# A change to a kernel

A Trainium2 kernel in Tile. Each change is traced through the code before it is run; then its result is given, and at the end why.

## The inputs

From the reference program:

~~~python
D_MODEL = 1024
BATCH = 1
SEQ = 2048
DEPTH = 1
DEC_BATCH = 8
DEC_SEQ = 4
PAST_LEN = 16384
PAGE_SIZE = 128
MIX_WIDTH = 2 * D_MODEL
SSD_WIDTH = MIX_WIDTH // 2
SSD_HEAD_DIM = 64
SSD_HEADS = SSD_WIDTH // SSD_HEAD_DIM
SSD_GROUPS = 2
SSD_STATE = 128
SSD_CONV_DIM = SSD_WIDTH + 2 * SSD_GROUPS * SSD_STATE
GDN_WIDTH = MIX_WIDTH - SSD_WIDTH
GDN_HEAD_DIM = 128
GDN_HEADS = GDN_WIDTH // GDN_HEAD_DIM
GDN_KEY_WIDTH = GDN_HEADS * GDN_HEAD_DIM
GDN_CONV_DIM = 2 * GDN_KEY_WIDTH + GDN_WIDTH
CONV_K = 4
CHUNK = 64
NORM_EPS = 1e-6
ADA_DIM = 3 * D_MODEL
IN_SIZES = (SSD_WIDTH, SSD_CONV_DIM, SSD_HEADS, GDN_WIDTH, GDN_CONV_DIM, GDN_HEADS, GDN_HEADS)
IN_DIM = sum(IN_SIZES)
kernel_name = "hymba_ssd_gdn_adaln_step"
_first_inputs = setup_inputs
_narrow_inputs = setup_inputs
~~~

The reference program's inputs, by name, type and shape:

~~~text
x_prompt: float32 [1, 2048, 1024]
x_sample: float32 [8, 4, 1024]
state_ssd_conv: float32 [1, 8, 3, 1536]
state_ssm: float32 [1, 8, 16, 64, 128]
state_gdn_conv: float32 [1, 8, 3, 3072]
state_gdn: float32 [1, 8, 8, 128, 128]
c_prompt: float32 [1, 1024]
c_sample: float32 [8, 1024]
norm_w: float32 [1, 1024]
w_ada: float32 [1, 1024, 3072]
b_ada: float32 [1, 3072]
w_in: float32 [1, 1024, 6688]
ssd_conv_w: float32 [1, 4, 1536]
ssd_conv_b: float32 [1, 1536]
ssd_dt_bias: float32 [1, 16]
ssd_a_log: float32 [1, 16]
ssd_d: float32 [1, 16]
ssd_norm_w: float32 [1, 1024]
gdn_conv_w: float32 [1, 4, 3072]
gdn_dt_bias: float32 [1, 8]
gdn_a_log: float32 [1, 8]
gdn_norm_w: float32 [1, 128]
w_out: float32 [1, 2048, 1024]
final_norm_w: float32 [1024]
~~~

## The kernel

This version passes the check below. Parts that the changes do not touch are left out, as marked.

~~~python
from contextlib import ExitStack, contextmanager
import concourse.bass as bass
import concourse.tile as tile
from concourse import mybir
from concourse._compat import with_exitstack
F32 = mybir.dt.float32
F32R = mybir.dt.float32r
AF = mybir.ActivationFunctionType
ALU = mybir.AluOpType
X = mybir.AxisListType.X
P = 128
DM = 1024
SEQ = 2048
KD = 8
T = 512
NPC = SEQ // T
NC = T // P
NS = 32
SP = 3
NB = 8
PK = 4
NH = 4
EPS = 1e-6
NT = 36
def _bc(ap, shape):
    while len(ap.shape) < len(shape):
        ap = ap.unsqueeze(len(ap.shape))
    return ap.to_broadcast(shape)
# ... lines 29 to 34 left out
):
# ... lines 36 to 38 left out
    def nm(t):
        cnt[0] += 1
        return f"{t}_{cnt[0]}"
    def mk(pool, shape, tag, dt=F32):
        return pool.tile(shape, dt, tag=tag, name=nm(tag))
    const = ctx.enter_context(tc.tile_pool(name="const", bufs=1))
    dram = ctx.enter_context(tc.tile_pool(name="dram", bufs=1, space=bass.MemoryType.DRAM))
    ph1 = ctx.enter_context(ExitStack())
    pools = {}
    def psum_pools(stack, sizes, **kw):
        for tag, n in sizes.items():
            pools[tag] = stack.enter_context(
                tc.tile_pool(name=nm("ps" + tag), bufs=n, space=bass.MemoryType.PSUM, **kw))
    psum_pools(ph1, dict(ip=3, bk=3, ch=1, o=1))
    def psum(tag):
        return pools[tag].tile([P, 512], F32, tag=tag, name=nm("p" + tag))
    mixd = dram.tile([SEQ + NS, 2 * DM], F32, name="mixd")
    gated = dram.tile([9, DM], F32, name="gated")
    zsd = dram.tile([NS, 2 * DM], F32, name="zsd")
    cs = const.tile([P, 360], F32, name="cs")
# ... lines 59 to 66 left out
    vec = const.tile([P, 220], F32, name="vec")
# ... lines 68 to 71 left out
    ct = const.tile([P, KD, 9], F32, name="ct")
    nc.sync.dma_start(ct[:], c_t)
    rw = const.tile([P, 64], F32, name="rw")
    nc.sync.dma_start(rw[:], rows.partition_broadcast(P))
    ones = const.tile([P, P], F32, name="ones")
    g.memset(ones[:], 1.0)
    mhalf = const.tile([P, 8], F32, name="mhalf")
    g.memset(mhalf[:], -0.5)
    def rsq(out, in_):
        n = in_.shape[0]
        g.tensor_tensor(out, in_, mhalf[0:n, 0:in_.shape[1]], ALU.pow)
    cw = const.tile([P, NT, 4], F32, name="cw")
    cb = const.tile([P, NT], F32, name="cb")
    v.tensor_scalar(cw[:], vec[:, 40:184].rearrange("p (t k) -> p t k", k=4), 0.5, None, ALU.mult)
    v.tensor_scalar(cb[:], vec[:, 184:220], 0.5, None, ALU.mult)
    gbias = rw[:, 0:24]
    dskip = rw[:, 48:64]
    nega = const.tile([P, 24], F32, name="nega")
    s.activation(nega[:], rw[:, 24:48], AF.Exp)
    v.tensor_scalar(nega[:], nega[:], -1.0, None, ALU.mult)
    mod = const.tile([P, KD, 9], F32, name="mod")
    s1 = const.tile([P, KD, 9], F32, name="s1")
    hw = ph1.enter_context(tc.tile_pool(name="hw", bufs=1))
    wp = ph1.enter_context(tc.tile_pool(name="wp", bufs=NH))
    xr = ph1.enter_context(tc.tile_pool(name="xr", bufs=3))
    keep = ph1.enter_context(tc.tile_pool(name="keep", bufs=1))
    b1 = ph1.enter_context(tc.tile_pool(name="b1", bufs=1))
    b2 = ph1.enter_context(tc.tile_pool(name="b2", bufs=2))
    pt2 = ph1.enter_context(tc.tile_pool(name="pt2", bufs=2))
    b4 = ph1.enter_context(tc.tile_pool(name="b4", bufs=5))
    trp = ph1.enter_context(tc.tile_pool(name="trp", bufs=4))
    cvp = ph1.enter_context(tc.tile_pool(name="cvp", bufs=6))
    events = []
    def at(tau, f):
        events.append((tau, len(events), f))
    marks = {}
    now = [0.0]
    def mark(e, ins):
        marks.setdefault(e, []).append((now[0], ins))
        return ins
    @contextmanager
    def hold(*engs, lag=0.0):
        with ExitStack() as st:
            for e in engs:
                old = [i for t, i in marks.get(e, ()) if t <= now[0] - lag]
                if old:
                    st.enter_context(tc.issue_after(old[-1].ins))
            yield
    th9 = keep.tile([P, KD, 9], F32, name="th9")
    sc = keep.tile([P, KD, 9], F32, name="sc")
# ... lines 122 to 124 left out
    ADA = ("kT", "vs", "qd", "kd", "A", "U")
# ... lines 126 to 141 left out
    def ada_shift(hb):
        ada_cols(hb, mod[:, hb * 4:hb * 4 + 4, :])
    def ada_scale(hb):
        ks = slice(hb * 4, hb * 4 + 4)
        ada_cols(2 + hb, s1[:, ks, :])
        v.scalar_tensor_tensor(s1[:, ks, :], s1[:, ks, :], 1.0, _bc(nw[:, ks], [P, 4, 9]), ALU.add, ALU.mult)
    def ada_gate(j):
        pa = []
        def part(k0):
# ... lines 151 to 156 left out
            if k0 == KD - 2:
                brow = mk(b2, [P, NC, P], "E")[:].rearrange("p c t -> p (c t)")[0:9]
                nc.sync.dma_start(brow, b_gate[j * 512:(j + 1) * 512].partition_broadcast(9))
                rowt = mk(trp, [P, T], "tr")[0:9]
                v.tensor_tensor(rowt, pa[0][0:9, :], brow, ALU.add)
                nc.sync.dma_start(gated[:, j * 512:(j + 1) * 512], rowt)
        return part
    hhi = hw.tile([P, KD, T + NS], F32R, name="hhi")
    hlo = hw.tile([P, KD, T + NS], F32R, name="hlo")
    wghi = keep.tile([P, KD, 32], F32R, name="wghi")
    wglo = keep.tile([P, KD, 32], F32R, name="wglo")
    halo = keep.tile([P, NT, 3], F32, name="halo")
    g.memset(halo[:], 0.0)
    sraw = dram.tile([P, NT, NS], F32, name="sraw")
    sg = keep.tile([P, 8, P], F32, name="sg")
    g.memset(sg[:], 0.0)
    hs = keep.tile([P, 2, 512], F32, name="hs")
    g.memset(hs[:], 0.0)
    dtx = keep.tile([P, 8, 64], F32, name="dtx")
    dt2 = keep.tile([P, 8, 64], F32, name="dt2")
    p1x = keep.tile([P, 8, 64], F32, name="p1x")
    p2x = keep.tile([P, 8, 64], F32, name="p2x")
    for t in (dtx, dt2, p1x, p2x):
        g.memset(t[:], 0.0)
    lid = keep.tile([P, 8, 32], F32, name="lid")
    lgt = mk(b1, [P, 8, 32], "tl")
    g.memset(lid[:], 1.0)
    g.memset(lgt[:], 1.0)
    for q in range(4):
        for t, base in ((lid, -q), (lgt, -q - 1)):
            tq = t[32 * q:32 * q + 32]
            g.affine_select(tq, tq, pattern=[[-4, 8], [1, 32]], compare_op=ALU.is_ge, fill=0.0, base=base,
                            channel_multiplier=0)
    g.tensor_tensor(lid[:], lid[:], lgt[:], ALU.subtract)
    def split(hi, lo, src):
        s.copy(hi, src)
        v.tensor_tensor(lo, src, hi, ALU.subtract)
    def rstd(ssq, n, scale):
        w = ssq.shape[1]
        m = mk(b2, [P, NC], "m1")[0:n, 0:w]
        v.tensor_scalar(m, ssq, scale, EPS, ALU.mult, ALU.add)
        r = mk(b2, [P, NC], "r1")[0:n, 0:w]
        rsq(r, m)
        return r
    def load_wg():
        wg = mk(xr, [P, T], "xin")[:, 0:KD * 32].rearrange("p (k c) -> p k c", k=KD)
        nc.sync.dma_start(wg, w_gate)
        split(wghi[:], wglo[:], wg)
    def row_stats(src, n, ss, pool, tag):
        sh = mk(b2, [P, 2], "ssq2")
        xs = []
        for i in range(2):
            xt = mk(pool, [P, T], tag)
            nc.sync.dma_start(xt[0:n], src[:, i * 512:(i + 1) * 512])
            jk = mk(b1, [P, 512], "xsq", mybir.dt.bfloat16)
            s.activation(jk[0:n], xt[0:n], AF.Square, accum_out=sh[0:n, i:i + 1])
            xs.append(xt)
        v.tensor_tensor(ss, sh[0:n, 0:1], sh[0:n, 1:2], ALU.add)
        return xs
    stats = {}
    def stat_tile(p, tt, pool, tag):
        if tt == 0:
            stats[p] = mk(b1, [P, NC], "xss")
        t0 = p * T + tt * P
        row_stats(x_p[t0:t0 + P], P, stats[p][:, tt:tt + 1], pool, tag)
    def stat_row(p):
        r = rstd(stats[p][:], P, 1.0 / DM)
        dg = mk(b2, [P, NC, P], "E")
        for c in range(NC):
            v.tensor_scalar(dg[:, c, :], ident, r[:, c:c + 1], None, ALU.mult)
        pr = psum("bk")
        pe.matmul(pr[:], ones[:], dg[:].rearrange("p c t -> p (c t)"), start=True, stop=True)
        rb = mk(b1, [P, T], "sq")
        s.copy(rb[:], pr[:])
        stats[p] = rb
    xks = {}
    def stat_first():
        pr = psum("bk")
        for k in range(KD):
            xks[k] = xk = (mk(cvp, [P, T], "cv") if k < 6 else mk(b1, [P, T], ("xD", "xdt")[k - 6]))[:]
            nc.sync.dma_start(xk, x_pT[:, k, 0:T])
            sq_ = mk(b2, [P, NC, P], "EL"[k % 2])[:].rearrange("p c t -> p (c t)")
            s.activation(sq_, xk, AF.Square)
            for c in range(NC):
                pe.matmul(pr[:, c:c + 1], sq_[:, c * P:(c + 1) * P], ones[:, 0:1], start=(k == 0 and c == 0),
                          stop=(k == KD - 1), skip_group_check=True)
        stats[0] = mk(b1, [P, NC], "xss")
        v.tensor_copy(stats[0][:], pr[:, 0:NC])
    def h_load(p, k):
        if p:
            xks[k] = mk(trp, [P, T], "tr")[:]
            nc.sync.dma_start(xks[k], x_pT[:, k, p * T:(p + 1) * T])
        (g if p and k < PK else v).tensor_tensor(xks[k], xks[k], stats[p][:], ALU.mult)
    def h_make(p, k):
        xk = xks.pop(k)
        s.activation(hhi[:, k, 0:T], xk, AF.Identity, bias=mod[:, k, 0:1], scale=s1[:, k, 0:1])
        v.tensor_scalar(xk, xk, s1[:, k, 0:1], mod[:, k, 0:1], ALU.mult, ALU.add)
        v.tensor_tensor(hlo[:, k, 0:T], xk, hhi[:, k, 0:T], ALU.subtract)
    def h_sample():
        ss = mk(b2, [P, 1], "ssq")[0:NS]
# ... lines 257 to 271 left out
    def gate_set(n, m, raw, tril, allones):
        def t(tag, w=24):
            return mk(b1, [P, w, m], f"g{m}_" + tag)[0:n]
# ... lines 275 to 292 left out
        v.tensor_tensor(e, e, ln, ALU.mult)
        sp = mk(b2 if m > 1 else const, [P, 24, m], f"g{m}_sp")[0:n]
        v.scalar_tensor_tensor(sp, u, 0.0, e, ALU.max, ALU.add)
        be = mk(b2 if m > 1 else const, [P, 8, m], f"g{m}_be")[0:n]
        s.activation(be, rt[:, 24:32, :], AF.Tanh, scale=0.5)
        v.tensor_scalar(be, be, 0.5, 0.5, ALU.mult, ALU.add)
# ... lines 299 to 305 left out
        pe.matmul(pc[0:n, 128:128 + w24], allones, agf, start=True, stop=True)
        gc = mk(b2 if m > 1 else const, [P, 24, m], f"g{m}_gc")[0:n]
        gcf = gc.rearrange("p h c -> p (h c)")
        v.tensor_copy(gcf, pc[0:n, 0:w24])
        ec = mk(b2 if m > 1 else const, [P, 24, m], f"g{m}_ec")[0:n]
        s.activation(ec, gc, AF.Exp)
        ed = mk(b2 if m > 1 else const, [P, 24, m], f"g{m}_ed")[0:n]
        edf = ed.rearrange("p h c -> p (h c)")
        v.tensor_tensor(edf, pc[0:n, 128:128 + w24], gcf, ALU.subtract)
        s.activation(ed, ed, AF.Exp)
        nec = mk(b2 if m > 1 else const, [P, 8, m], f"g{m}_nec")[0:n]
        v.tensor_scalar(nec, ec[:, 16:24, :], -1.0, None, ALU.mult)
        d = dict(n=n, m=m, sp=sp, be=be, gc=gc, ec=ec, ed=ed, nec=nec, ag=ag)
        if m > 1:
            et = mk(b2 if m > 1 else const, [P, 24, m], f"g{m}_et")[0:n]
            s.activation(et.rearrange("p h c -> p (h c)"), pc[0:n, 128:128 + w24], AF.Exp)
            d["et"] = et
# ... lines 323 to 327 left out
        rd = dram.tile([w24, n], F32, name=nm("rowsd"))
# ... lines 329 to 331 left out
    def gates(p):
        n = T + (NS if p == SP else 0)
        gr = mk(b1, [P, T], "sq")[0:32]
        grs = mk(b1, [P, NS], "grs")[0:32]
        nh = 2 if p == SP else 1
        w = n // nh
        for q in range(2):
            if q == 0 or p == SP:
                pg = psum("bk")
                i = 0
            c0 = q * w if p == SP else 0
            for k in (range(KD) if p == SP else range(q * 4, q * 4 + 4)):
                for a, b in ((wghi, hhi), (wghi, hlo), (wglo, hhi)):
                    pe.matmul(pg[0:32, 0:w], a[:, k, :], b[:, k, c0:c0 + w], start=(i == 0), stop=(i == 3 * KD - 1))
                    i += 1
            if i == 3 * KD:
                wq = min(w, T - c0)
                s.copy(gr[:, c0:c0 + wq], pg[0:32, 0:wq])
                if wq < w:
                    s.copy(grs, pg[0:32, wq:w])
            yield
        pt = psum("bk")
        for c in range(NC):
            pe.transpose(pt[:, c * 32:(c + 1) * 32], gr[:, c * P:(c + 1) * P], ident[0:32, 0:32])
        if p == SP:
            pe.transpose(pt[0:NS, 128:160], grs, ident[0:32, 0:32])
        raw = mk(b1, [P, NC + 1, 32], "g_raw")
        v.tensor_copy(raw[:, 0:NC], pt[:, 0:NC * 32].rearrange("p (c h) -> p c h", h=32))
        if p == SP:
            v.tensor_copy(raw[0:NS, NC, :], pt[0:NS, 128:160])
        state["raw"] = raw
        for d in gate_set(P, NC, raw[:, 0:NC, :], tri, ones[:]):
            if d:
                state[p] = d
            yield
    def gates_s():
        raw = state["raw"]
        for d in gate_set(NS, 1, raw[0:NS, NC:NC + 1, :], tri_s, blk_s):
            if d:
                state["s"] = d
            else:
                yield
        yield
        d = state["s"]
        agb = mk(b1, [P, 24, NB], "gs_agb")[0:NS]
        v.tensor_tensor(agb, _bc(d["ag"][:, :, 0], [NS, 24, NB]), bm_s.unsqueeze(1).to_broadcast([NS, 24, NB]),
                        ALU.mult)
        pc = psum("bk")
        pe.matmul(pc[:, 0:24 * NB], ones[0:NS, :], agb.rearrange("p h b -> p (h b)"), start=True, stop=True)
        et = const.tile([P, 24, NB], F32, name="gs_et")
        s.activation(et[:].rearrange("p h b -> p (h b)"), pc[:, 0:24 * NB], AF.Exp)
        d["et"] = et
        yield
    zw = {}
    n = 0
    for pr in range(4):
        zw["z", pr] = n
        n += 2
        for i in range(2):
            zw["g", pr * 2 + i] = n
            n += 3
        if pr % 2 == 1:
            zw["s", pr // 2] = n
            n += 10
    halves = []
    wt = {}
    def want(i0):
        for j in range(i0, min(i0 + NH, len(halves))):
# ... lines 400 to 404 left out
            if two:
                src = w_in[n:n + 2, :, hf * 2:hf * 2 + 2, :].rearrange("t p k c -> p t k c")
                mark("SP", nc.sync.dma_start(raw[:].rearrange("p (t k c) -> p t k c", t=2, k=2), src))
            else:
                mark("SP", nc.sync.dma_start(rv, w_in[n][:, hf * 4:hf * 4 + 4, :]))
            hi = mk(wp, [P, 4, P], "whi", F32R)
# ... lines 411 to 414 left out
    def halo_terms(t0, n):
        hc = mk(b2, [P, 6, 3], "hc")
        tm = mk(b2, [P, 6, 2], "hct")
        h, w = halo[:, t0:t0 + n, :], cw[:, t0:t0 + n, :]
        g.tensor_tensor(hc[:, 0:n, :], h, _bc(w[:, :, 0], [P, n, 3]), ALU.mult)
        g.tensor_tensor(tm[:, 0:n, :], h[:, :, 1:3], _bc(w[:, :, 1], [P, n, 2]), ALU.mult)
        g.tensor_tensor(hc[:, 0:n, 0:2], hc[:, 0:n, 0:2], tm[:, 0:n, :], ALU.add)
        g.tensor_tensor(tm[:, 0:n, 0:1], h[:, :, 2:3], _bc(w[:, :, 2], [P, n, 1]), ALU.mult)
        g.tensor_tensor(hc[:, 0:n, 0:1], hc[:, 0:n, 0:1], tm[:, 0:n, 0:1], ALU.add)
        return hc
    fills = []
    def fill(tau, parts):
        d = {}
        fills.append((tau, parts, d))
        return d
    def conv_tile(tau, n, p, ci, hc, dst):
        d = fill(tau, [(n, 0, False), (n, 1, False)])
        def mm(pp, hf, cols, i):
            hi, lo = wt[d["i0"] + hf]
            for k in range(4):
                kk = hf * 4 + k
                for a, b in ((hi, hhi), (hi, hlo), (lo, hhi)):
                    pe.matmul(pp, a[:, k, :], b[:, kk, cols], start=(i == 0), stop=(i == 23))
                    i += 1
        def conv(pp, c0, w, u, tail, hcv):
            s.activation(u[:, c0:c0 + w], pp[:, 0:w], AF.Identity, bias=cb[:, ci:ci + 1], scale=cw[:, ci, 3:4])
            for k in range(3):
                dd = 3 - k
                v.scalar_tensor_tensor(u[:, c0 + dd:c0 + w], pp[:, 0:w - dd], cw[:, ci, k:k + 1],
                                       u[:, c0 + dd:c0 + w], ALU.mult, ALU.add)
                if tail is not None:
                    v.scalar_tensor_tensor(u[:, c0:c0 + dd], tail[:, 3 - dd:3], cw[:, ci, k:k + 1],
                                           u[:, c0:c0 + dd], ALU.mult, ALU.add)
            if c0 == 0:
                v.tensor_tensor(u[:, 0:3], u[:, 0:3], hcv, ALU.add)
            if c0 + w == T:
                v.tensor_copy(halo[:, ci, :], pp[:, w - 3:w])
            s.activation(pp[:, 0:w], u[:, c0:c0 + w], AF.Tanh)
            mark("DVE", v.scalar_tensor_tensor(u[:, c0:c0 + w], pp[:, 0:w], 1.0, u[:, c0:c0 + w], ALU.add, ALU.mult))
        def q0():
            want(d["i0"])
            d["pp"] = pp = psum("ip")
            if p != SP:
                mm(pp[:], 0, slice(0, T), 0)
                return
            nb = (T + NS) // 2
            mm(pp[:, 0:nb], 0, slice(0, nb), 0)
            mm(pp[:, 0:nb], 1, slice(0, nb), 12)
            d["u"] = u = dst()
            d["tail"] = tail = mk(b2, [P, 3], "tail")
            s.copy(tail[:], pp[:, nb - 3:nb])
            conv(pp, 0, nb, u, None, hc())
        def q1():
            if p != SP:
                want(d["i0"] + 1)
                mm(d["pp"][:], 1, slice(0, T), 12)
                conv(d["pp"], 0, T, dst(), None, hc())
                return
            nb = (T + NS) // 2
            w = T - nb
            pp = psum("ip")
            mm(pp[:, 0:nb], 0, slice(nb, 2 * nb), 0)
            mm(pp[:, 0:nb], 1, slice(nb, 2 * nb), 12)
            sr = mk(b2, [P, NS], "sr")
            s.copy(sr[:], pp[:, w:nb])
            nc.sync.dma_start(sraw[:, ci, :], sr[:])
            conv(pp, nb, w, d["u"], d["tail"], None)
        at(tau, q0)
        at(tau + 1, q1)
    def z_pair(tau, n, p, mcol, done):
        d = fill(tau, [(n, j, True) for j in range(4)])
        def quantum(j):
            want(d["i0"] + j)
            ws = [w[:].rearrange("p (t k) c -> p t k c", t=2) for w in wt[d["i0"] + j]]
            for bk in range(2):
                if j == 0:
                    d[bk] = psum("ip")
                for k in range(2 * j, 2 * j + 2):
                    for i in range(2):
                        c = bk * 2 + i
                        cols = slice(c * P, (c + 1) * P)
                        zmm(d[bk][:, i * 256:(i + 1) * 256], k, cols, ws, i == 0)
            if p == SP:
                if j == 0:
                    d["s"] = psum("bk")
                for k in range(2 * j, 2 * j + 2):
                    zmm(d["s"][0:NS, 0:256], k, slice(T, T + NS), ws, True)
            if j == 3:
                zt = mk(b4, [P, NC, 256], "z")
                for bk in range(2):
                    zf = zt[:, bk * 2:bk * 2 + 2, :].rearrange("p a b -> p (a b)")
                    s.activation(zf, d[bk][:], AF.Tanh, scale=0.5)
                    v.scalar_tensor_tensor(zf, zf, 1.0, d[bk][:], ALU.add, ALU.mult)
                if p == SP:
                    zs_ = mk(trp, [P, T], "tr")[0:NS, 0:256]
                    s.activation(zs_, d["s"][0:NS, 0:256], AF.Tanh, scale=0.5)
                    v.scalar_tensor_tensor(zs_, zs_, 1.0, d["s"][0:NS, 0:256], ALU.add, ALU.mult)
                    nc.sync.dma_start(zsd[:, mcol:mcol + 256], zs_)
                done(zt)
        def zmm(out, k, cols, ws, first):
            for e, (a, b) in enumerate(((hhi, 0), (hhi, 1), (hlo, 0))):
                pe.matmul(out.rearrange("p (t c) -> p t c", t=2), a[:, k, cols], ws[b][:, :, k % 2, :],
                          start=(first and k == 0 and e == 0), stop=(k == KD - 1 and e == 2), skip_group_check=True)
        for j in range(4):
            at(tau + j, lambda j=j: quantum(j))
    def gdn_pair(p, pr, so, zq, e, dch):
        st = dict()
        h0 = 2 * pr
        G = lambda: state[p]
        def pair_tile(tag):
            st[tag] = mk(pt2, [P, 8, P], tag)
            return st[tag]
        def kdst(b):
            if b == 0:
                pair_tile("kT")
            return st["kT"][:, b * 4:b * 4 + 4, :].rearrange("p c t -> p (c t)")
        def tdst(name, b):
            st[name, b] = mk(trp, [P, T], "tr")
            return st[name, b][:]
        def kT(b, c):
            return st["kT"][:, b * 4 + c, :]
        tiles_ = []
        for b, j in ((0, 1), (0, 0), (1, 1), (1, 0), (0, 2), (1, 2)):
            dst = (lambda b=b: kdst(b)) if j == 1 else (lambda b=b, j=j: tdst("qkv"[j], b))
            tiles_.append((zw["g", h0 + b] + j, 3 * (h0 + b) + j, lambda b=b, j=j: st["hc"][:, 3 * b + j, :], dst))
        def get_hc():
            st["hc"] = halo_terms(6 * pr, 6)
        at(so - 1, get_hc)
        z_pair(zq, zw["z", pr], p, DM + pr * 256, lambda zt: st.update(z=zt))
        for i, (n, ci, hc, dst) in enumerate(tiles_):
            conv_tile(so + 2 * i, n, p, ci, hc, dst)
        def e_load(b):
            st["E", b] = eb = mk(b2, [P, NC, P], "E")
            hh = 16 + h0 + b
            with hold("SP"):
                nc.sync.dma_start(eb[:].rearrange("p c t -> p (c t)"),
                                  G()["rd"][hh * NC:(hh + 1) * NC, :].rearrange("c t -> (c t)").partition_broadcast(P))
        def e_make(b):
            eb = st["E", b]
            hh = 16 + h0 + b
            if b == 0:
                pair_tile("qd")
            with hold("ACT"):
                s.activation(st["qd"][:, b * 4:b * 4 + 4, :], eb[:], AF.Exp)
            g.tensor_tensor(eb[:], eb[:], _bc(G()["gc"][:, hh, :], [P, NC, P]), ALU.subtract)
            g.affine_select(eb[:], eb[:], pattern=[[0, NC], [1, P]], compare_op=ALU.is_ge, fill=-1e30, base=0,
                            channel_multiplier=-1)
            s.activation(eb[:], eb[:], AF.Exp)
        for b in range(2):
            at(so + (8.3 if pr == 0 else 4.2) + 0.8 * b, lambda b=b: e_load(b))
            at(so + (9.9 if pr == 0 else 6.2) + b * 1.1, lambda b=b: e_make(b))
        def turn(src):
            pt = psum("bk")
            for c in range(NC):
                pe.transpose(pt[:, c * P:(c + 1) * P], src[:, c * P:(c + 1) * P], ident)
            return pt
        def squares(pt, n2, b):
            for c in range(NC):
                jk = mk(b1, [P, P], "njk", mybir.dt.bfloat16)
                s.activation(jk[:], pt[:, c * P:(c + 1) * P], AF.Square, accum_out=n2[:, b * NC + c:b * NC + c + 1])
        def trk(b):
            if b == 0:
                pair_tile("kd")
                st["nk"] = mk(b2, [P, 8], "nk")
            pt = turn(st["kT"][:, b * 4:b * 4 + 4, :].rearrange("p c t -> p (c t)"))
            squares(pt, st["nk"], b)
            v.tensor_tensor(st["kd"][:, b * 4:b * 4 + 4, :], pt[:].rearrange("p (c t) -> p c t", c=NC),
                            _bc(G()["ed"][:, 16 + h0 + b, :], [P, NC, P]), ALU.mult)
            if b == 1:
                nk = st["nk"]
                v.tensor_scalar(nk[:], nk[:], EPS, None, ALU.add)
                ri = mk(b2, [P, 8], "ri")
                rsq(ri[:], nk[:])
                rk = mk(b2, [P, 8], "rk")
                g.tensor_tensor(rk[:], nk[:], ri[:], ALU.mult)
                cj = mk(b2, [P, 8], "cj")
                g.tensor_tensor(cj[:], ri[:], ri[:], ALU.mult)
                g.tensor_tensor(cj[:].rearrange("p (b c) -> p b c", b=2), cj[:].rearrange("p (b c) -> p b c", b=2),
                                G()["be"][:, h0:h0 + 2, :], ALU.mult)
                ncj = mk(b2, [P, 8], "ncj")
                g.tensor_scalar(ncj[:], cj[:], -1.0, None, ALU.mult)
                st.update(rk=rk, cj=cj, ncj=ncj)
        def trq(b):
            if b == 0:
                st["nq"] = mk(b2, [P, 8], "nq")
            pt = turn(st["q", b])
            squares(pt, st["nq"], b)
            if b == 1:
                nq = st["nq"]
                v.tensor_scalar(nq[:], nq[:], EPS, None, ALU.add)
                ri = mk(b2, [P, 8], "ri")
                rsq(ri[:], nq[:])
                sq_ = mk(b2, [P, 8], "sqs")
                g.tensor_scalar(sq_[:], ri[:], float(P) ** -0.5, None, ALU.mult)
                st["s"] = sq_
        def trv(b):
            if b == 0:
                pair_tile("vs")
            pt = turn(st["v", b])
            v.tensor_tensor(st["vs"][:, b * 4:b * 4 + 4, :], pt[:].rearrange("p (c t) -> p c t", c=NC),
                            _bc(st["rk"][:, b * 4:b * 4 + 4], [P, NC, P]), ALU.mult)
        def kk(b):
            if b == 0:
                pair_tile("U")
                pair_tile("A")
            U, A, eb, qT = st["U"], st["A"], st["E", b], st["q", b]
            for c2 in range(NC // 2):
                pk = psum("bk")
                for i in range(2):
                    c = c2 * 2 + i
                    pe.matmul(pk[:, i * 256:i * 256 + 128], kT(b, c), kT(b, c), start=True, stop=True)
                    pe.matmul(pk[:, i * 256 + 128:i * 256 + 256], kT(b, c), qT[:, c * P:(c + 1) * P], start=True,
                              stop=True)
                for i in range(2):
                    c = c2 * 2 + i
                    v.scalar_tensor_tensor(U[:, b * 4 + c, :], pk[:, i * 256:i * 256 + 128],
                                           st["ncj"][:, b * 4 + c:b * 4 + c + 1], eb[:, c, :], ALU.mult, ALU.mult)
                v.tensor_tensor(A[:, b * 4 + c2 * 2:b * 4 + c2 * 2 + 2, :],
                                pk[:].rearrange("p (c i t) -> p c i t", c=2, i=2)[:, :, 1, :],
                                eb[:, c2 * 2:c2 * 2 + 2, :], ALU.mult)
            qd = st["qd"][:, b * 4:b * 4 + 4, :].rearrange("p c t -> p (c t)")
            g.tensor_tensor(qd, qd, qT[:], ALU.mult)
        for b in range(2):
            at(so + (5.2, 9.2)[b], lambda b=b: trk(b))
            at(so + (7.2, 11.2)[b], lambda b=b: trq(b))
            at(so + (13.4, 15.4)[b], lambda b=b: trv(b))
            at(so + (12.2, 14.2)[b], lambda b=b: kk(b))
        def ud_store():
            st["ud"] = ud = dram.tile([4, 8, 32, 32], F32, name=nm("ud"))
            for b in range(4):
                nc.sync.dma_start(ud[b].rearrange("c j i -> j c i"), st["U"][32 * b:32 * b + 32, :, 32 * b:32 * b + 32])
        def ul_load():
            st["ul"] = ul = mk(b1, [P, 1024], "ul")
            with hold("SP"):
                nc.sync.dma_start(ul[:], st["ud"][:].rearrange("b c j i -> (b c) (j i)").partition_broadcast(4))
            st["dl"] = dl = mk(b2, [P, 8, 32], "dl")
            g.tensor_copy(dl[:], lid[:])
            st["tl"] = mk(b1, [P, 8, 32], "tl")
        def lane(m):
            dl, tmp = st["dl"], st["tl"]
            ul = st["ul"][:].rearrange("p (j i) -> p j i", j=32)
            r = m // 4 + 1
            w = 31 - m
            with ExitStack() as stk:
                if m == 0:
                    stk.enter_context(hold("DVE", lag=2))
                if r == 1:
                    v.scalar_tensor_tensor(dl[:, 0, m + 1:32], ul[:, m, m + 1:32], dl[:, 0, m:m + 1],
                                           dl[:, 0, m + 1:32], ALU.mult, ALU.add)
                else:
                    v.tensor_tensor(tmp[:, 0:r, 0:w], _bc(dl[:, 0:r, m], [P, r, w]),
                                    ul[:, m, m + 1:32].unsqueeze(1).to_broadcast([P, r, w]), ALU.mult)
                    v.tensor_tensor(dl[:, 0:r, m + 1:32], dl[:, 0:r, m + 1:32], tmp[:, 0:r, 0:w], ALU.add)
        def dd_store():
            st["dd"] = dd = dram.tile([4, 8, 32, 32], F32, name=nm("dd"))
            nc.sync.dma_start(dd[:].rearrange("b c (r g) i -> g (b c) r i", g=4), st["dl"][:])
        def dd_load():
            U = st["U"]
            with hold("SP"):
                for b in range(4):
                    nc.sync.dma_start(U[32 * b:32 * b + 32, :, 32 * b:32 * b + 32],
                                      st["dd"][b].rearrange("c j i -> j c i"))
        at(so + 14.3, ud_store)
        at(so + 15.8, ul_load)
        for m in range(31):
            at(so + 18 + m * 0.23, lambda m=m: lane(m))
        at(so + 24.9, dd_store)
        at(so + 26.6, dd_load)
        def b2_0():
            U = st["U"]
            with hold("DVE", lag=2.6):
                v.transpose(dtx[0:32, :, 0:32], U[0:32, :, 0:32])
                v.transpose(dtx[64:96, :, 32:64], U[64:96, :, 64:96])
                v.transpose(dt2[0:32, :, 0:32], U[0:32, :, 0:32])
                v.transpose(dt2[32:64, :, 32:64], U[32:64, :, 32:64])
        def b2_1():
            U = st["U"]
            pw = psum("bk")
            for c in range(8):
                pe.matmul(pw[:, c * 64:(c + 1) * 64], U[:, c, :], dtx[:, c, :], start=True, stop=True)
            pwv = pw[:].rearrange("p (c n) -> p c n", c=8)
            v.tensor_copy(p1x[32:64, :, 0:32], pwv[32:64, :, 0:32])
            s.copy(p1x[96:128, :, 32:64], pwv[96:128, :, 32:64])
        def b2_2():
            U = st["U"]
            pz = psum("bk")
# ... lines 701 to 711 left out
        def b2_3():
            U = st["U"]
            pw = psum("bk")
            for c in range(8):
                pe.matmul(pw[:, c * 64:(c + 1) * 64], U[:, c, :], dt2[:, c, :], start=True, stop=True)
            s.copy(p2x[64:128], pw[64:128, :].rearrange("p (c n) -> p c n", c=8))
        def b2_4():
            U = st["U"]
            pz = psum("bk")
            for c in range(8):
                pe.matmul(pz[0:64, c * 64:(c + 1) * 64], p2x[:, c, :], U[:, c, 64:128], start=True, stop=True)
            v.tensor_copy(U[0:64, :, 64:128], pz[0:64, :].rearrange("p (c n) -> p c n", c=8))
        at(so + 32.4 + e, b2_0)
        for i, f in enumerate((b2_1, b2_2, b2_3, b2_4)):
            at(so + 33 + e + 1.3 * i, f)
        def hop(c, i):
            sl = [slice(b * P, (b + 1) * P) for b in range(2)]
            S = [sg[:, h0 + b, :] for b in range(2)]
# ... lines 730 to 741 left out
            elif i == 1:
# ... lines 743 to 746 left out
                for b in range(2):
                    s.mul(vp[:, b], p2[:, sl[b]], st["cj"][:, b * 4 + c:b * 4 + c + 1])
            else:
                p3, po, vp = psum("ch"), st["po"], st["vp"]
                for b in range(2):
# ... lines 752 to 760 left out
        def fin():
# ... lines 762 to 767 left out
            for i in range(8):
                b, c = divmod(i, 4)
                zs_ = z[:, c, b * P:(b + 1) * P]
                v.scalar_tensor_tensor(zs_, qd[:, i, :], co[:, i:i + 1], zs_, ALU.mult, ALU.mult)
            nc.sync.dma_start(mixd[p * T:(p + 1) * T, DM + pr * 256:DM + (pr + 1) * 256].rearrange(
                "(c t) d -> t c d", t=P), z[:])
        for c in range(NC):
            for i in range(3):
                at(so + 38.2 + e + (3 * c + i) * dch, lambda c=c, i=i: hop(c, i))
        at(so + 37.9 + e + 12 * dch, fin)
    def out_coef(st_s, ss, n, m, pool):
        a = mk(pool, [P, m], "oa")[0:n]
        g.tensor_tensor(a, st_s, st_s, ALU.mult)
        g.tensor_tensor(a, a, ss, ALU.mult)
        g.tensor_scalar(a, a, 1.0 / P, EPS, ALU.mult, ALU.add)
        b = mk(pool, [P, m], "ob")[0:n]
        rsq(b, a)
        g.tensor_tensor(b, b, st_s, ALU.mult)
        g.tensor_scalar(b, b, 0.5, None, ALU.mult)
        return b
    def ssd_out(n, py, poff, xD, ec, z0, z1, rows_, gi, p1, p2):
        t = mk(p1, [P, 512], "st")[0:n]
        v.tensor_tensor(t.rearrange("p (h d) -> p h d", h=8), poff.rearrange("p (h d) -> p h d", h=8),
# ... lines 791 to 800 left out
        v.tensor_scalar(m, ss, 0.25 / 512, EPS, ALU.mult, ALU.add)
        r = mk(p2, [P, 1], "yr")[0:n]
        rsq(r, m)
        v.tensor_scalar(y, y, r, 0.5, ALU.mult, ALU.mult)
        nc.sync.dma_start(mixd[rows_, gi * 512:(gi + 1) * 512], y)
    def ssd_group(p, gi, tx, tf, tch, dch):
        st = {}
        G = lambda: state[p]
        wn = zw["s", gi]
        h8 = slice(gi * 8, gi * 8 + 8)
        H = hs[:, gi, :]
        def get_hc():
            st["hc"] = halo_terms(24 + 6 * gi, 6)
        at(tx - 1.5, get_hc)
        def dst(i):
            st["cv", i] = mk(cvp, [P, T], "cv")
            return st["cv", i][:]
        for i, n in enumerate((wn + 2, wn + 5, wn + 6, wn + 7, wn + 8, wn + 9)):
            conv_tile(tx + 2 * i if i < 4 else tf + 2 * (i - 4), n, p, 24 + 6 * gi + i,
                      lambda i=i: st["hc"][:, i, :], lambda i=i: dst(i))
        for i in range(2):
            z_pair(tf + 4 + 4 * i, wn + 3 * i, p, gi * 512 + i * 256, lambda zt, i=i: st.update({("z", i): zt}))
        def chunk(c):
            cs_ = slice(c * P, (c + 1) * P)
            d = {}
            def load():
                rv = G()["rd"][:].rearrange("(h c) t -> h c t", c=NC)
                d["gms"] = []
                for q in range(2):
                    L = mk(b2, [P, 4, P], "L")
                    with hold("SP"):
                        nc.sync.dma_start(L[:], rv[gi * 8 + q * 4:gi * 8 + q * 4 + 4, c, :].partition_broadcast(P))
                    d["gms"].append(L)
            def decay():
                for q, L in enumerate(d["gms"]):
                    with hold("POOL"):
                        g.tensor_tensor(L[:], L[:], _bc(G()["gc"][:, gi * 8 + q * 4:gi * 8 + q * 4 + 4, c], [P, 4, P]),
                                        ALU.subtract)
                    g.affine_select(L[:], L[:], pattern=[[0, 4], [1, P]], compare_op=ALU.is_ge, fill=-1e30, base=0,
                                    channel_multiplier=-1)
                    s.activation(L[:], L[:], AF.Exp)
            def first():
                psc = psum("bk")
                BT, CT = st["cv", 4], st["cv", 5]
                pe.matmul(psc[:, 0:P], BT[:, cs_], CT[:, cs_], start=True, stop=True)
                pe.transpose(psc[:, P:2 * P], BT[:, cs_], ident)
                sct = mk(b1, [P, 2, P], "sct")
                s.copy(sct[:].rearrange("p a b -> p (a b)"), psc[:, 0:2 * P])
# ... lines 849 to 858 left out
                for L in d["gms"]:
                    v.tensor_tensor(L[:], sct[:, 0:1, :].to_broadcast([P, 4, P]), L[:], ALU.mult)
                d.update(sct=sct, xdt=xdt, xD=xD)
            def second():
                poff = psum("bk")
                pe.matmul(poff[:], st["cv", 5][:, cs_], H, start=True, stop=True)
                py = psum("bk")
                for i in range(8):
                    pe.matmul(py[:, i * 64:(i + 1) * 64], d["gms"][i // 4][:, i % 4, :],
                              d["xdt"][:, i * 64:(i + 1) * 64], start=True, stop=True)
                xdv = d["xdt"][:].rearrange("p (h d) -> p h d", h=8)
                g.tensor_tensor(xdv, xdv, _bc(G()["ed"][:, h8, c], [P, 8, 64]), ALU.mult)
                r0 = p * T + c * P
                ssd_out(P, py[:], poff[:], d["xD"][:], G()["ec"][:, h8, c], st["z", 0][:, c, :], st["z", 1][:, c, :],
                        slice(r0, r0 + P), gi, b1, b2)
            def third():
                pst = psum("bk")
                pe.matmul(pst[:], d["sct"][:, 1, :], d["xdt"][:], start=True, stop=True)
                Hv = H.rearrange("p (h d) -> p h d", h=8)
                v.tensor_tensor(Hv, Hv, _bc(G()["et"][:, h8, c], [P, 8, 64]), ALU.mult)
                v.tensor_tensor(H, H, pst[:], ALU.add)
            t = tch + c * dch
            at(t - 4.5, load)
            at(t - 2.5, decay)
            at(t, first)
            at(t + 3.3, second)
            at(t + 4.7, third)
        for c in range(NC):
            chunk(c)
    QP = 106
    for p in range(NPC):
        base = QP * p
        if p:
            for k in range(KD):
                at(base - (4.6 if k < 4 else 2.4 - 0.5 * (k - 4)), lambda p=p, k=k: h_load(p, k))
                at(base - 3.1 + k // 2, lambda p=p, k=k: h_make(p, k))
        gg = gates(p)
        for i, t in enumerate((0, 1, 2.6, 5.2, 7.2) if p else (0, 2.5, 3.6, 5.7, 7.3)):
            at(base + t, lambda gg=gg: next(gg))
        if p == SP:
            gs = gates_s()
            for i in range(4):
                at(base + 20.3 + 3 * i, lambda: next(gs, None))
        lp = p == NPC - 1
        gdn_pair(p, 0, base + 2, base + 14, 2, 1.32)
        ssd_group(p, 0, base + 18, base + 42, base + 50.5, 4.9)
        gdn_pair(p, 1, base + 26, base + 38, 2, 1.4)
        gdn_pair(p, 2, base + 54, base + 66, 2, 1.4)
        ssd_group(p, 1, base + 70, base + 94, base + 102.5, 4.9)
        gdn_pair(p, 3, base + 78, base + 90, 0.3 if lp else 2, 1.3 if lp else 1.4)
        if p + 1 < NPC:
            for tt in range(NC):
                at(base + 60.4 + 4 * tt, lambda p=p, tt=tt: stat_tile(p + 1, tt, xr, "xin"))
            at(base + 90.4, lambda p=p: stat_row(p + 1))
            if p + 1 == SP:
                at(base + 94.4, h_sample)
    for _, parts, d in sorted(fills, key=lambda e: e[0]):
        d["i0"] = len(halves)
        halves.extend(parts)
    end = QP * NPC
    for j in range(2):
        part = ada_gate(j)
        for i in range(4):
            at(end + 1.5 + 8 * j + 2 * i, lambda part=part, i=i: part(2 * i))
    def second_half():
        ada_shift(1)
        ada_scale(1)
        for k in range(4, KD):
            h_load(0, k)
            h_make(0, k)
    at(2.3, second_half)
    with tc.manual_schedule(engines={mybir.EngineType.PE}):
# ... lines 931 to 935 left out
        for k in range(4):
            h_load(0, k)
            h_make(0, k)
        for now[0], _, f in sorted(events, key=lambda e: e[:2]):
            f()
    nc.sync.dma_start(conv_p, halo[:].rearrange("p t r -> p (t r)"))
    nc.sync.dma_start(ssm_p, hs[:].rearrange("p a b -> p (a b)"))
    nc.sync.dma_start(gdn_p, sg[:].rearrange("p a b -> p (a b)"))
    ph1.close()
    psum_pools(ctx, dict(ip=3, bk=2, ch=2, o=1), reuse_waits="tile")
    def pool2(name, bufs):
        return ctx.enter_context(tc.tile_pool(name=name, bufs=bufs, reuse_waits="tile"))
# ... lines 948 to 950 left out
    for k in range(16):
        wo = pool2(f"wo{k}", 1)
        wohi.append(wo.tile([P, DM], F32R, name=f"wohi{k}"))
        wolo.append(wo.tile([P, DM], F32R, name=f"wolo{k}"))
    w1 = pool2("w1", 1)
    gp = w1.tile([P, DM], F32, name="gp")
    nc.sync.dma_start(gp[:], gated[0, :].partition_broadcast(P))
    fw = w1.tile([P, DM], F32, name="fw")
    nc.sync.dma_start(fw[:], fnw.partition_broadcast(P))
    gsm = w1.tile([NS, DM], F32, name="gsm")
    for b in range(NB):
        nc.sync.dma_start(gsm[b * 4:(b + 1) * 4, :], gated[1 + b, :].partition_broadcast(4))
    def load_wo(k):
        raw = mk(c2, [P, DM], "x2")
        nc.sync.dma_start(raw[:], w_out[k * P:(k + 1) * P, :])
        v.tensor_scalar(raw[:], raw[:], mixw[:, k:k + 1], None, ALU.mult)
        split(wohi[k][:], wolo[k][:], raw[:])
    def out_quarter(n, pos, q, mx, k0, tag="ch"):
        pt = psum(tag)
        for k in range(4):
            kk = k0 + k
            pe.transpose(pt[:, k * P:k * P + n], mx[0:n, kk * P:(kk + 1) * P], ident[0:n, 0:n])
        mh = mk(c3, [P, 4, P], "mh", F32R)
        ml = mk(c3, [P, 4, P], "ml", F32R)
# ... lines 975 to 977 left out
        for k in range(4):
            for hb in range(2):
                ns_ = slice(hb * 512, (hb + 1) * 512)
                for j, (a, b) in enumerate(((mh, wohi), (mh, wolo), (ml, wohi))):
                    pe.matmul(pos[hb][0:n, :], a[:, k, 0:n], b[q * 4 + k][:, ns_],
                              start=(q == 0 and k == 0 and j == 0), stop=(q == 3 and k == 3 and j == 2))
    def load_mx(r0, n, q, w):
        mx = mk(c2, [P, DM], "mx2")
        nc.sync.dma_start(mx[0:n, 0:w], mixd[r0:r0 + n, q * 512:q * 512 + w])
        return mx
# ... lines 988 to 1012 left out
    def out_tile(r0, n, gate, xsrc, ydst):
        pos = [psum("ip"), psum("ip")]
        for q in range(4):
            if q % 2 == 0:
                mx = load_mx(r0, n, q, 1024)
            out_quarter(n, pos, q, mx, q % 2 * 4)
        out_end(n, pos, gate, xsrc, ydst)
# ... lines 1020 to 1044 left out
    def decay_s(h0, n, G):
        es = mk(s1p, [P, n, NS], "ses%d" % n)[0:NS]
        nc.sync.dma_start(es, G["rd"][h0:h0 + n, :].partition_broadcast(NS))
        v.tensor_tensor(es, es, _bc(G["gc"][:, h0:h0 + n, 0], [NS, n, NS]), ALU.subtract)
        v.tensor_tensor(es, es, neg_s.unsqueeze(1).to_broadcast([NS, n, NS]), ALU.min)
        s.activation(es, es, AF.Exp)
        return es
    def gdn_sample(h, G):
# ... lines 1053 to 1083 left out
        A = mk(s2p, [P, NS], "sA")[0:NS]
        v.tensor_tensor(A, pt[0:NS, 2 * P:2 * P + NS], es, ALU.mult)
        U = mk(s2p, [P, NS], "sU")[0:NS]
# ... lines 1087 to 1095 left out
        kqv = kq[:, 0:476].rearrange("p (b s) -> p b s", s=68)
        for j, t in enumerate((kT, qT)):
            g.tensor_copy(kqv[:, :, 32 * j:32 * j + 4], t[:, 0:28].rearrange("p (b t) -> p b t", b=7))
            g.tensor_copy(kq[:, 476 + 32 * j:480 + 32 * j], t[:, 28:32])
# ... lines 1100 to 1122 left out
        co = out_coef(sc_, ss, NS, 1, s2p)
        zt = wk2[:, 2, :]
        nc.sync.dma_start(zt, zsd[:, DM + h * P:DM + (h + 1) * P])
        mx = wk2[:, 3, :]
        v.scalar_tensor_tensor(mx, ot, co, zt, ALU.mult, ALU.mult)
        nc.sync.dma_start(mixd[SEQ:SEQ + NS, DM + h * P:DM + (h + 1) * P], mx)
        for i in range(2):
            vm = mk(s1p, [P, 4, P], "xD" if i == 0 else "st")[0:NS]
            v.tensor_tensor(vm, vp.unsqueeze(1).to_broadcast([NS, 4, P]), _bc(bm_s[:, i * 4:i * 4 + 4], [NS, 4, P]),
                            ALU.mult)
# ... lines 1133 to 1138 left out
    def ssd_sample(gi, G):
        h8 = slice(gi * 8, gi * 8 + 8)
        es = decay_s(gi * 8, 8, G)
        cv = conv_s_tiles(24 + 6 * gi, 6)
        BT, CT = cv[:, 4, :], cv[:, 5, :]
        pt = psum("bk")
# ... lines 1145 to 1161 left out
        py = psum("o")
# ... lines 1163 to 1170 left out
        for i in range(2):
            t = mk(s1p, [P, 4, P], "st" if i == 0 else "sth")[0:NS]
            v.tensor_tensor(t, btm.unsqueeze(1).to_broadcast([NS, 4, P]), _bc(bm_s[:, i * 4:i * 4 + 4], [NS, 4, P]),
                            ALU.mult)
            bms.append(t)
        poff = psum("bk")
        for b in range(NB):
            hb = mk(s3p, [P, 512], "L")
            nc.sync.dma_start(hb[:], h0_ssm[gi, b])
            pe.matmul(poff[0:NS, :], cm[:, b * NS:(b + 1) * NS], hb[:], start=(b == 0), stop=(b == NB - 1))
            pu = psum("bk")
# ... lines 1182 to 1184 left out
            v.tensor_tensor(hb[:], hb[:], pu[:], ALU.add)
            nc.sync.dma_start(ssm_s[gi, b], hb[:])
        zt = mk(s1p, [P, 512], "sth")[0:NS]
        nc.sync.dma_start(zt, zsd[:, gi * 512:(gi + 1) * 512])
        ssd_out(NS, py[0:NS, :], poff[0:NS, :], xD, G["ec"][:, h8, 0], zt[:, 0:256], zt[:, 256:512],
                slice(SEQ, SEQ + NS), gi, s1p, s2p)
    extra = [lambda h=h: gdn_sample(h, state["s"]) for h in range(8)]
    extra += [lambda gi=gi: ssd_sample(gi, state["s"]) for gi in range(2)]
    for t in range(G0, SEQ // P):
        if extra:
# ... lines 1195 to 1197 left out
_OUTS = [
# ... lines 1199 to 1201 left out
def _layout(inp):
# ... lines 1203 to 1207 left out
    offs = []
    for pr in range(4):
        offs += [zg + pr * 256, zg + pr * 256 + 128]
        for h in (2 * pr, 2 * pr + 1):
# ... lines 1212 to 1225 left out
    for gi in range(2):
# ... lines 1227 to 1268 left out
    def conv(t, nb):
        og = np.zeros((1, nb, 3, 3072), np.float32)
        os_ = np.zeros((1, nb, 3, 1536), np.float32)
        for n, (k, o) in enumerate(tiles):
            (og if k == "g" else os_)[0, :, :, o:o + P] = t[:, n].transpose(1, 2, 0)
        return os_, og
# ... lines 1275 to 1281 left out
def kernel(**inputs):
# ... lines 1283 to 1290 left out
    for name, a in arr.items():
        arrays[f"in_{name}"] = a
        args.append(nc.dram_tensor(f"in_{name}", a.shape, _mybir.dt.from_np(a.dtype), kind="ExternalInput").ap())
    for name, shape in _OUTS:
        args.append(nc.dram_tensor(f"out_{name}", shape, _mybir.dt.from_np(_np.dtype("float32")),
# ... lines 1296 to 1301 left out
~~~

## The check

Each version is built for the chip and then run in the instruction-level simulator with its race detector on. The run must end, and the outputs must be finite and agree with the reference within bounds. A version can fail by a data race, a semaphore race, a deadlock, NaN or inf, wrong values, a read of memory that it has not written, or a refusal by the build. The simulator fills memory that was never written with NaN and refuses most reads of bytes that still belong to an earlier tile. Tile gives a tile its slot at its first write; tiles of one tag take their slots in the order in which the code first writes them, while other ready work may be reordered; a deadlock over slots is found when the kernel is built.

## Change 1, to the kernel above

~~~diff
--- before.py
+++ after.py
@@ -98,7 +98,7 @@
     b1 = ph1.enter_context(tc.tile_pool(name="b1", bufs=1))
     b2 = ph1.enter_context(tc.tile_pool(name="b2", bufs=2))
     pt2 = ph1.enter_context(tc.tile_pool(name="pt2", bufs=2))
-    b4 = ph1.enter_context(tc.tile_pool(name="b4", bufs=5))
+    b4 = ph1.enter_context(tc.tile_pool(name="b4", bufs=4))
     trp = ph1.enter_context(tc.tile_pool(name="trp", bufs=4))
     cvp = ph1.enter_context(tc.tile_pool(name="cvp", bufs=6))
     events = []
@@ -235,7 +235,7 @@
         for k in range(KD):
             xks[k] = xk = (mk(cvp, [P, T], "cv") if k < 6 else mk(b1, [P, T], ("xD", "xdt")[k - 6]))[:]
             nc.sync.dma_start(xk, x_pT[:, k, 0:T])
-            sq_ = mk(b2, [P, NC, P], "EL"[k % 2])[:].rearrange("p c t -> p (c t)")
+            sq_ = mk(b2 if k % 2 else b4, [P, NC, P], "LE"[k % 2])[:].rearrange("p c t -> p (c t)")
             s.activation(sq_, xk, AF.Square)
             for c in range(NC):
                 pe.matmul(pr[:, c:c + 1], sq_[:, c * P:(c + 1) * P], ones[:, 0:1], start=(k == 0 and c == 0),
@@ -561,8 +561,8 @@
                             channel_multiplier=-1)
             s.activation(eb[:], eb[:], AF.Exp)
         for b in range(2):
-            at(so + (8.3 if pr == 0 else 4.2) + 0.8 * b, lambda b=b: e_load(b))
-            at(so + (9.9 if pr == 0 else 6.2) + b * 1.1, lambda b=b: e_make(b))
+            at(so + (9.4 if pr == 0 else 4.2) + 0.8 * b, lambda b=b: e_load(b))
+            at(so + (11.2 if pr == 0 else 6.8) + b * 1.1, lambda b=b: e_make(b))
         def turn(src):
             pt = psum("bk")
             for c in range(NC):
@@ -635,10 +635,10 @@
             qd = st["qd"][:, b * 4:b * 4 + 4, :].rearrange("p c t -> p (c t)")
             g.tensor_tensor(qd, qd, qT[:], ALU.mult)
         for b in range(2):
-            at(so + (5.2, 9.2)[b], lambda b=b: trk(b))
-            at(so + (7.2, 11.2)[b], lambda b=b: trq(b))
+            at(so + ((8.4, 9.9) if pr == 0 else (5.2, 9.2))[b], lambda b=b: trk(b))
+            at(so + ((7.4, 11.2) if pr == 0 else (7.2, 11.2))[b], lambda b=b: trq(b))
             at(so + (13.4, 15.4)[b], lambda b=b: trv(b))
-            at(so + (12.2, 14.2)[b], lambda b=b: kk(b))
+            at(so + ((13.6, 14.9) if pr == 0 else (12.2, 14.2))[b], lambda b=b: kk(b))
         def ud_store():
             st["ud"] = ud = dram.tile([4, 8, 32, 32], F32, name=nm("ud"))
             for b in range(4):
@@ -648,7 +648,6 @@
             with hold("SP"):
                 nc.sync.dma_start(ul[:], st["ud"][:].rearrange("b c j i -> (b c) (j i)").partition_broadcast(4))
             st["dl"] = dl = mk(b2, [P, 8, 32], "dl")
-            g.tensor_copy(dl[:], lid[:])
             st["tl"] = mk(b1, [P, 8, 32], "tl")
         def lane(m):
             dl, tmp = st["dl"], st["tl"]
@@ -658,6 +657,8 @@
             with ExitStack() as stk:
                 if m == 0:
                     stk.enter_context(hold("DVE", lag=2))
+                if m == 0:
+                    v.tensor_copy(dl[:], lid[:])
                 if r == 1:
                     v.scalar_tensor_tensor(dl[:, 0, m + 1:32], ul[:, m, m + 1:32], dl[:, 0, m:m + 1],
                                            dl[:, 0, m + 1:32], ALU.mult, ALU.add)
@@ -677,9 +678,9 @@
         at(so + 14.3, ud_store)
         at(so + 15.8, ul_load)
         for m in range(31):
-            at(so + 18 + m * 0.23, lambda m=m: lane(m))
-        at(so + 24.9, dd_store)
-        at(so + 26.6, dd_load)
+            at(so + 20.5 + m * 0.23, lambda m=m: lane(m))
+        at(so + 27.7, dd_store)
+        at(so + 29.4, dd_load)
         def b2_0():
             U = st["U"]
             with hold("DVE", lag=2.6):
@@ -816,10 +817,10 @@
             st["cv", i] = mk(cvp, [P, T], "cv")
             return st["cv", i][:]
         for i, n in enumerate((wn + 2, wn + 5, wn + 6, wn + 7, wn + 8, wn + 9)):
-            conv_tile(tx + 2 * i if i < 4 else tf + 2 * (i - 4), n, p, 24 + 6 * gi + i,
+            conv_tile(tx + 2 * i if i < 4 else tf + 6 * (i - 4), n, p, 24 + 6 * gi + i,
                       lambda i=i: st["hc"][:, i, :], lambda i=i: dst(i))
         for i in range(2):
-            z_pair(tf + 4 + 4 * i, wn + 3 * i, p, gi * 512 + i * 256, lambda zt, i=i: st.update({("z", i): zt}))
+            z_pair(tf + 2 + 6 * i, wn + 3 * i, p, gi * 512 + i * 256, lambda zt, i=i: st.update({("z", i): zt}))
         def chunk(c):
             cs_ = slice(c * P, (c + 1) * P)
             d = {}
@@ -827,7 +828,7 @@
                 rv = G()["rd"][:].rearrange("(h c) t -> h c t", c=NC)
                 d["gms"] = []
                 for q in range(2):
-                    L = mk(b2, [P, 4, P], "L")
+                    L = mk(b4, [P, 4, P], "L")
                     with hold("SP"):
                         nc.sync.dma_start(L[:], rv[gi * 8 + q * 4:gi * 8 + q * 4 + 4, c, :].partition_broadcast(P))
                     d["gms"].append(L)
@@ -878,8 +879,8 @@
                 v.tensor_tensor(Hv, Hv, _bc(G()["et"][:, h8, c], [P, 8, 64]), ALU.mult)
                 v.tensor_tensor(H, H, pst[:], ALU.add)
             t = tch + c * dch
-            at(t - 4.5, load)
-            at(t - 2.5, decay)
+            at(t - 6, load)
+            at(t - 2.8, decay)
             at(t, first)
             at(t + 3.3, second)
             at(t + 4.7, third)
@@ -893,7 +894,7 @@
                 at(base - (4.6 if k < 4 else 2.4 - 0.5 * (k - 4)), lambda p=p, k=k: h_load(p, k))
                 at(base - 3.1 + k // 2, lambda p=p, k=k: h_make(p, k))
         gg = gates(p)
-        for i, t in enumerate((0, 1, 2.6, 5.2, 7.2) if p else (0, 2.5, 3.6, 5.7, 7.3)):
+        for i, t in enumerate((0, 1, 2.9, 7.3, 9.3) if p else (0, 2.5, 4.1, 8.3, 10.3)):
             at(base + t, lambda gg=gg: next(gg))
         if p == SP:
             gs = gates_s()
@@ -901,10 +902,10 @@
                 at(base + 20.3 + 3 * i, lambda: next(gs, None))
         lp = p == NPC - 1
         gdn_pair(p, 0, base + 2, base + 14, 2, 1.32)
-        ssd_group(p, 0, base + 18, base + 42, base + 50.5, 4.9)
+        ssd_group(p, 0, base + 18, base + 42, base + 53, 4.6)
         gdn_pair(p, 1, base + 26, base + 38, 2, 1.4)
         gdn_pair(p, 2, base + 54, base + 66, 2, 1.4)
-        ssd_group(p, 1, base + 70, base + 94, base + 102.5, 4.9)
+        ssd_group(p, 1, base + 70, base + 94, base + 105, 4.6)
         gdn_pair(p, 3, base + 78, base + 90, 0.3 if lp else 2, 1.3 if lp else 1.4)
         if p + 1 < NPC:
             for tt in range(NC):
~~~

### Trace

1. Hunks in order.
   - `b4` goes from bufs 5 to 4 (tag "z").
   - `stat_first` uses `b4`/"L" for even k and `b2`/"E" for odd k.
   - `e_load`/`e_make` move.
   - `trk`, `trq` and `kk` move for pr 0.
   - The copy `lid`→`dl` moves from GpSimd in `ul_load` to VectorE in `lane(0)`.
   - Lanes start at so+20.5, `dd_store` is at 27.7 and `dd_load` at 29.4.
   - The ssd conv tiles 4 and 5 move to tf and tf+6, and the z pairs to tf+2 and tf+8.
   - Chunk "L" moves from `b2` to `b4`, with load at t-6 and decay at t-2.8.
   - The gates steps move.
   - ssd `tch` moves from 50.5/102.5 to 53/105, and `dch` from 4.9 to 4.6.

2. Space. A "z" tile is 4×256×4 = 4096 B, so five become four: -4096. "L" in `b2` was 2×2048 and is now 4×2048 in `b4`: +4096. The net is 0 on printed lines. `"LE"[k%2]` gives "L" for even k, matching `b4`. `h_sample` is left out and may name tags; no guess is made.

3. Do four "z" slots suffice? Allocation happens at quantum 3; release happens at `fin`, or at `second` of chunk 3.
   - gdn0: 17 to 57.7. gdn1: 41 to 82.7. ssd0: 47 and 53 to 70.1.
   - gdn2: 69 to 110.7. gdn3: 93 to 134.7. ssd1: 99 and 105 to 122.1. Next gdn0: 123.
   - At 53 four are live. At 69 gdn0 is gone, so four again. At 105 the live ones are gdn2, gdn3 and two ssd: four. At 123 only gdn3 is left.

   The count never needs a fifth.

4. Gates against readers. The old code ran `trk(0)` at 7.2 with gates steps at 5.7 and 7.3, so `state[0]` was set by the fourth step and `rd` could follow in the fifth. Now those are at 8.3 and 10.3. `trk(0)` is at 2+8.4 = 10.4 and `e_load(0)` at 11.4. For p>0 the fifth step is at 9.3. Every printed reader follows its writer.

5. "E" has two slots. pr 0 loads at so+9.4 and 10.2, makes at 11.2 and 12.3, and `kk` reads at 13.6 and 14.9. For pr 3, `kk(0)` at 90.2 frees one slot before `stat_row` at 90.4. "tr": q0, q1, v0 and v1 are the four; they free at 13.6, 14.9, 13.4 and 15.4 past so, before the SP z store at base+17 takes one. q1 frees at base+16.9 and v0 at 15.4, so that closes.

6. Lanes. `dl` is first written by `v.tensor_copy(dl[:], lid[:])` at m = 0, before the first `scalar_tensor_tensor` on `dl`. Both operands are fp32 SBUF from partition 0. Lane 30 is at 20.5+6.9 = 27.4 and the store at 27.7; the load at 29.4 precedes `b2_0` at 34.4 (32.7 for the last pair). The same-engine read after write gets its semaphore from Tile. `ul` and `tl` recur 24 or more later, after 27.4.

7. Weight order. ssd0 now runs conv 42–43, z 44–47, conv 48–49, z 50–53, and gdn2 starts at 54. `fills` is sorted by tau, and these do not interleave. In ssd1, z quantum j reads k = 2j and 2j+1 at 102+j; `h_make` writes k = 0 at 102.9 and k = 2 at 103.9, each after its reader. Conv 5 ends at 101. `want` is partly left out.

8. "L" in `b4`. Chunk c+2 loads at t+3.2, with `second(c)` at t+3.3 still to read. Chunks c and c+1 hold the four slots, so the load waits for `second(c)`. The PE work of `second(c)` needs only already loaded L tiles, so this wait ends.

9. Chunk overlap. `first` is at t, `third` at t+4.7, and the next `first` at t+4.6. The old spacing 4.9 put `third(c)` ahead; now `first(c+1)` is traced before `third(c)`. `sct` is `mk(b1, ...)`, one slot, and `third` reads `d["sct"][:, 1, :]` and `d["xdt"]`. So `s.copy(sct...)` of c+1 must wait for the PE matmul of `third(c)`. PE order is fixed by `manual_schedule(engines={PE})`. Does this close a cycle? The printed PE work of `first(c+1)` reads only cv tiles and does not itself wait for the new `sct`.

10. PSUM "bk" has three slots. `first(c+1)` takes `psc`, which cannot be evacuated before `third(c)`. The x transposes, 4×128 columns, need a full bank of their own beside `psc`. Their lines are in the left-out part of `first`; their tag and the pool of `xdt` are not printed. `stat_first` does use `b1` tags "xD" and "xdt" for exactly such tiles, and `second` keeps both of its PSUM tiles in "bk". If this bank is "bk" and is evacuated into the single `xdt`, two slots are stuck, and `third(c)` needs `pst = psum("bk")`, the third slot.

11. Who else holds "bk" across a swap? The ssd0 swaps are 57.6/57.7, 62.2/62.3 and 66.8/66.9; the ssd1 swaps are 109.6/109.7, 114.2/114.3 and 118.8/118.9.
    - `b2_2` of gdn1 is at 62.3, and that of gdn3 is at 114.3 for p < 3, but its printed `pz` has no dependence on `sct` and drains itself.
    - `z_pair` at p == SP does `d["s"] = psum("bk")` at j = 0 and reads it out only at j = 3. gdn2 has zq = 66, so it is held from 66 to 69.

    At p = 3 the order is: `d["s"]` at 66, `psc(3)` and the x bank at 66.8, `pst` of `third(2)` at 66.9. That makes a fourth request on three slots.

12. The cycle. `pst` waits for a "bk" slot. `d["s"]` frees only after PE quantum 3 at 69, behind `third(2)` on PE. `psc(3)` frees only after the `sct` copy, which waits for `third(2)`; the x bank waits likewise for `xdt`. Nothing can move. In the old order `third(2)` came before `first(3)`, so no such wait existed.

13. For p < 3 there is no `d["s"]`, and the swap only delays. ssd1 at p = 2 swaps at the next base+3.6, 8.2 and 12.8, before z at 14. The other SP z pairs (38, 44, 50, 90, 96, 102) miss every swap.

14. Weighing. Slot counts, gates order, lanes and weight order close. The one new inversion is `third(c)` behind `first(c+1)` on one-slot tiles, meeting the long-held `d["s"]` at 66.8 of the last pass. It rests partly on the left-out x transposes using "bk"; with another tag it would merely be late. The forecast is a slot deadlock found at the build.

Verdict before the run: it deadlocks (chance of passing: 42 in 100).

### Result

The version read memory that it had not written, or went out of bounds.

~~~text
RuntimeError: Attempt to read data for sbuf tensor U_181_922 (id: 178) accessed memory that's potentially conflicting with
  - U_38_276 (line 43, id: 59)
~~~

## Trying a fix

The message says that a read of `U_181_922` (id 178) touched bytes still belonging to `U_38_276` (id 59), so the newer tile had not written them. `kk(b)` writes only chunks b*4 to b*4+3 of "U", while `ud_store` reads all eight chunks. Before the change `kk(1)` was at so+14.2 and `ud_store` at so+14.3. The hunk that moves `kk` puts pair 0's `kk(1)` at so+14.9 and leaves `ud_store` at 14.3, so the store is traced with chunks 4 to 7 unwritten and has no writer to wait for. `U_38` is likely a tile of the left-out ada code, given "U" in `ADA`. The store must follow `kk(1)`. Moving the store keeps the later `kk`; other pairs still have 14.2 before 14.3. The remaining moved printed readers follow their writers.

~~~diff
--- before.py
+++ after.py
@@ -676,5 +676,5 @@
                     nc.sync.dma_start(U[32 * b:32 * b + 32, :, 32 * b:32 * b + 32],
                                       st["dd"][b].rearrange("c j i -> j c i"))
-        at(so + 14.3, ud_store)
+        at(so + (15.1 if pr == 0 else 14.3), ud_store)
         at(so + 15.8, ul_load)
         for m in range(31):
~~~

For pair 0 the order becomes `kk(1)` at so+14.9, `ud_store` at 15.1, `ul_load` at 15.8 and lanes from 20.5, so every byte of "U" has its writer before the store. The move adds no SBUF tile and no PE work. The version already got through the build, so the forecast slot deadlock did not appear; a small shift of `ud_store` should not create one. The remaining risk is a later fault that this early stop hid. Chance of passing: 84 in 100.

The patched version passed the check.

The run confirms that tracing `ud_store` after `kk(1)` removes the refused read, and that the build and the outputs pass with the rest of change 1 in place; the patched version was not run on a chip. The patch cures the fault and adds no data dependency beyond it. For pair 0 it narrows the gap to `ul_load` from 1.5 to 0.7. The older tile's origin stays a guess at left-out lines.

## Why change 1 failed

The deciding rule is Tile's: a read traced before a write gets no dependency on that write; only the later write waits for the read. A tile whose writers fill it in parts is therefore safe to read as a whole only behind its last writer. The passing kernel was protected by a gap of 0.1 in the event list, the same for every pair.

The results on a chip would be wrong too (not run): the second head's inverse would be computed from stale blocks, and `dd_load` would write it over `U`'s diagonal blocks.

The trace in hindsight. Step 6 missed the fault: it starts at `dl` and the lanes and never sets `ud_store` against the moved `kk`. Step 1 had listed `kk` as moved, and step 5 even quotes its new times, but only to free "E" and "tr" slots. Step 4's "Every printed reader follows its writer" covers only the readers of the gates; step 6 puts `b2_0` behind `dd_load`, but no step did the same for `ud_store` and `kk`. Step 14 was therefore false in calling `third(c)` behind `first(c+1)` "the one new inversion": `ud_store` ahead of `kk(1)` was another. The unchanged context line `at(so + 14.3, ud_store)` and the `:` over eight chunks showed the fault.

Steps 10 to 12 built a deadlock on the guess that the x transposes hold "bk". The failing version got past the build, and the patched version passes with `dch` 4.6 and the same `first` and `third` times, so that deadlock does not exist. Step 5 also says that the four "tr" tiles free before base+17; v1 is read by `trv(1)` at base+17.4.

To carry over. When a change moves a tile's writer in a time-sorted event list, compare its new time with every reader of that tile, also those whose lines are unchanged, and check which part of the tile each writer call fills.
